# A change to a kernel

A Trainium2 kernel in Tile. Each change is traced through the code before it is run; then its result is given, and at the end why.

## The inputs

From the reference program:

~~~python
D_MODEL = 1024
BATCH = 1
SEQ = 256
DEPTH = 1
HEAD_DIM = 64
SB_HEADS = 8
MB_HEADS = 8
SB_WIDTH = SB_HEADS * HEAD_DIM
MB_WIDTH = MB_HEADS * HEAD_DIM
SB_QBLOCK = 128
MB_BLOCK = 256
MB_TOPK = 3
MB_QCHUNK = 64
REL_BUCKETS = 32
REL_MAX_DIST = 128
IN_WIDTH = 3 * SB_WIDTH + 3 * MB_WIDTH + 2 * D_MODEL
N_EXPERTS = 64
N_GROUPS = 8
TOPK_GROUPS = 4
TOPK_EXPERTS = 8
EXPERT_FF = 256
SHARED_FF = 256
ROUTED_SCALE = 2.5
MOE_ROW_BLOCK = 256
N_MOD = 6
EPS = 1e-6
NEG = -1e30
D_CONV = D_MODEL
CONV_WIDTH = 3
MLA_HEADS = 8
QK_NOPE = 128
QK_ROPE = 64
V_HEAD = 128
Q_LORA = 256
KV_LORA = 128
ROPE_THETA = 10000.0
Q_BLOCK = 128
MEM_LEN = 256
MEM_HEADS = 4
MEM_HEAD_DIM = D_MODEL // MEM_HEADS
N_EXPERTS_2 = 16
EXPERT_FF_2 = 1024
CAPACITY_FACTOR = 2
IN_COLS = 3 * D_CONV + Q_LORA + KV_LORA + QK_ROPE + 2 * D_MODEL
_drawn_inputs = setup_inputs
def setup_inputs(seed=0):
    out = dict(first_inputs(seed))
    for name, value in second_inputs(seed + 1).items():
        if name != "x":
            out[name + "_2"] = value
    return out
def setup_inputs(seed=0):
    import zlib
    import numpy as np
    out = dict(_drawn_inputs(seed))
    spreads = {}
    factors = {'norm_mix_g_2': 2.917,
     'conv_b_2': 4.249,
     'q_norm_g_2': 8.0,
     'kv_norm_g_2': 8.0,
     'b_gate_2': 8.0,
     'norm_mem_g_2': 8.0,
     'norm_memkv_g_2': 8.0,
     'norm_moe_g_2': 10.209,
     'norm_final_g_2': 8.031}
    for name, (base, spread) in spreads.items():
        noise = np.random.default_rng([zlib.crc32(name.encode()), seed]).standard_normal(out[name].shape)
        drawn = base * np.exp(spread * noise) if base else spread * noise
        out[name] = __import__('jax').numpy.asarray(drawn.astype(out[name].dtype))
    for name, factor in factors.items():
        out[name] = (out[name] * factor).astype(out[name].dtype)
    return out
~~~

## The kernel

This version passes the check below. Parts that the changes do not touch are left out, as marked.

~~~python
import math
from collections import deque
from contextlib import ExitStack, nullcontext
import numpy as np
import concourse.bass as bass
import concourse.tile as tile
from concourse import mybir
from concourse.masks import make_identity
F32 = mybir.dt.float32
F32R = mybir.dt.float32r
BF16 = mybir.dt.bfloat16
I32 = mybir.dt.int32
AF = mybir.ActivationFunctionType
ALU = mybir.AluOpType
AX = mybir.AxisListType.X
PSUM = bass.MemoryType.PSUM
DRAM = bass.MemoryType.DRAM
P = 128
T = 256
D = 1024
KD = D // P
# ... lines 22 to 38 stand in the diff
            out.append(g)
    return out
GROUP_PAIRS = _group_pairs()
TAP = None
def tap(nc, name, ap):
    if TAP is not None and name in TAP:
        nc.sync.dma_start(TAP[name], ap)
def body(tc, I, out):
    nc = tc.nc
    ctx = ExitStack()
    const = ctx.enter_context(tc.tile_pool(name="const", bufs=1))
    dram = ctx.enter_context(tc.tile_pool(name="dram", bufs=1, space=DRAM))
# ... lines 51 to 54 left out
    def bank(tag="d"):
        return banks["pool"].tile([P, 512], F32, name="ps_" + tag, tag=tag, bufs=banks["bufs"][tag])
    def big(slot, shape, dt, name):
        return const.tile(shape, dt, name=name, tag=f"m{slot}")
# ... lines 59 to 65 left out
    lanes = deque()
    def ring_tile():
        w = big(lanes[0], [P, 2048], F32, "w")
        lanes.rotate(-1)
        return w
    def add_lanes(*ids):
        lanes.extend(ids)
    def drop_lanes(*ids):
        for i in ids:
            lanes.remove(i)
    def load(src):
        w = ring_tile()
        w = w[:, :src.shape[-1]]
        nc.sync.dma_start(w, src)
        return w
    def cload(name, shape, dt=F32, eng=None):
        t = const.tile(shape, dt, name="c_" + name)
        (eng or nc.scalar).dma_start(t, I[name])
        return t
    vec = cload("vec", list(I["vec"].shape), eng=nc.sync)
    xT = big(0, [P, KD, T], F32, "xT")
    def col(name, n):
        o = VEC[name]
        return vec[:, o:o + n]
    ident = const.tile([P, P], F32, name="ident")
    make_identity(nc, ident)
# ... lines 92 to 96 left out
    nc.vector.tensor_add(ident2, ident[:, :64], ident[:, 64:])
    ident32 = const.tile([P, 32], F32, name="ident32")
    nc.vector.tensor_add(ident32, ident2[:, :32], ident2[:, 32:])
    iota = col("iota", P)
    iotac = col("iotac", 1)
    slotc = lambda n: col("iotac" if n == 1 else f"slot{n}", 1)
    own = lambda n: col(f"own{n}", 2 * n)
    before = const.tile([P, T], BF16, name="before")
    nc.gpsimd.memset(before, 1.0)
    nc.gpsimd.affine_select(out=before, in_=before, pattern=[[1, T]], base=0, channel_multiplier=-1,
                            compare_op=ALU.is_gt, fill=0.0)
    after = const.tile([64, 64], F32, name="after")
    nc.gpsimd.memset(after, 1.0)
    nc.gpsimd.affine_select(out=after, in_=after, pattern=[[-1, 64]], base=0, channel_multiplier=1,
                            compare_op=ALU.is_gt, fill=0.0)
# ... lines 112 to 114 left out
    def squares(pool, acc, src, ks, scale=None, eng=None):
        for k in ks:
            sq = acc if k == 0 else pool.tile([P, T], F32, name="sq", tag="t1", bufs=5)
            last = nc.scalar.activation(sq, src[:, k], AF.Square, scale=1.0 if scale is None else scale[:, k:k + 1])
            if k:
                (eng or nc.gpsimd).tensor_add(acc, acc, sq)
        return last
    def token_sums(acc):
        ps = bank("t")
# ... lines 124 to 126 left out
    def rsqrt_of(pool, ms, width, after=None):
# ... lines 128 to 138 left out
        nc.scalar.activation(y, y, AF.Exp, scale=-0.5)
# ... lines 140 to 146 left out
        ps = bank(tag)
# ... lines 148 to 151 left out
    def order(late, early):
        tc.add_manual_dep(late.ins, early.ins.name,
# ... lines 154 to 167 left out
    def split(src, hi, lo, eng=nc.vector):
# ... lines 169 to 195 left out
        def chunk(self, w, nk, ncols, eng=nc.vector):
# ... lines 197 to 226 left out
    mem_k = big(1, [P, KD, T], F32, "mem_k")
# ... lines 228 to 237 left out
    def ada(ps, u, first, last, pair):
        for half in range(2):
            w = load(I["w_ada"][2 * pair + half]).rearrange("p (k n) -> p k n", k=4)
            for j in range(4):
                mm = nc.tensor.matmul(ps[32 * j:32 * j + 32], scz[:, 4 * half + j, 31 - u:63 - u], w[:, j],
# ... lines 243 to 254 left out
    hm = big(2, [P, KD, T], F32, "hm")
# ... lines 256 to 270 left out
    rmc = const.tile([P, 2], F32, name="rmc")
# ... lines 272 to 296 left out
    for i in range(4):
        mm = ada(ps_a, i, i == 0, i == 3, i)
# ... lines 299 to 305 left out
    bias = big(11, [P, 8, 256], F32, "bias")
    for i in range(4):
        ps = bank("t")
# ... lines 309 to 323 left out
    caprow = const.tile([1, 64], F32, name="caprow")
    nc.gpsimd.dma_start(caprow, I["caprow"])
    qk = {}
    for nm, slot in (("sb", 3), ("mb", 4)):
# ... lines 328 to 375 left out
    def scores(lhs, rhs, n, i0, l0, nl, r0, nr, stop=True):
# ... lines 377 to 383 left out
    def softplus(ps, nq, name):
# ... lines 385 to 387 left out
        nc.scalar.activation(t, t, AF.Exp, scale=-1.0)
        nc.scalar.activation(t, t, AF.Ln, bias=1.0)
        sp = (keep() if nq == P else spl()).rearrange("p (h q) -> p h q", q=nq)
        nc.vector.scalar_tensor_tensor(sp.rearrange("p h q -> p (h q)"), f, 0.0, t, op0=ALU.max, op1=ALU.add)
        nc.gpsimd.affine_select(out=sp, in_=sp, pattern=[[0, 512 // nq], [1, nq]], base=0, channel_multiplier=-1,
                                compare_op=ALU.is_gt, fill=0.0)
        return sp
    def stick(ps, nq):
        a = (keep() if nq == P else aTs()).rearrange("p (h q) -> p h q", q=nq)
        nc.scalar.activation(a, ps, AF.Exp)
        nc.gpsimd.affine_select(out=a, in_=a, pattern=[[0, 512 // nq], [1, nq]], base=0, channel_multiplier=-1,
                                compare_op=ALU.is_gt, fill=0.0)
        return a
    def av(nm, v, j, a0, a1):
        ps = bank("t").rearrange("p (a t) -> p a t", a=2)
# ... lines 403 to 429 left out
    def mb_p(n, i0, qb):
        nk = P * (qb + 1)
        pss = scores(qk["q_mb"], qk["k_mb"], n, i0, qb * P, P, 0, nk)
        ps_ = []
        for r in range(2):
            s = pa.tile([P, n, nk], F32, name="mb_s", tag="t512", bufs=3)
            nc.vector.tensor_add(s, pss[r], bias[:, 2 * i0 + r:2 * (i0 + n - 1) + r + 1:2, T - nk:])
            m = pa.tile([P, n], F32, name="mb_m", tag="mbm", bufs=4)
            nc.vector.reduce_max(m, s, axis=AX)
            nc.vector.tensor_scalar(m, m, -1.0, 0.0, op0=ALU.mult, op1=ALU.add)
            l = pa.tile([P, n], F32, name="mb_l", tag="mbl", bufs=4)
            for i in range(n):
                nc.scalar.activation(s[:, i], s[:, i], AF.Exp, bias=m[:, i:i + 1], accum_out=l[:, i:i + 1])
            nc.vector.reciprocal(l, l)
            p = (keep() if nk == P else spl()).rearrange("p (h q) -> p h q", h=n)
            for i in range(n):
                nc.gpsimd.tensor_scalar(p[:, i], s[:, i], l[:, i:i + 1], 0.0, op0=ALU.mult, op1=ALU.add)
            ps_.append(p)
# ... lines 448 to 450 left out
    for j in range(2):
        p1 = mb_p(2, 2 * j, 1)
        a0 = []
        for r in range(2):
            ps = bank("t").rearrange("p (h q) -> p h q", h=2)
            for i in range(2):
                nc.tensor.transpose(ps[:, i, :P], p0[r][:, 2 * j + i], ident)
                nc.tensor.transpose(ps[:, i, P:], p1[r][:, i, :P], ident)
            a = aTs().rearrange("p (h q) -> p h q", h=2)
            nc.vector.tensor_copy(a, ps)
            a0.append(a)
        ps = bank("t").rearrange("p (h q) -> p h q", h=4)
        for r in range(2):
            for i in range(2):
                nc.tensor.transpose(ps[:, 2 * r + i], p1[r][:, i, P:], ident)
# ... lines 466 to 472 stand in the diff
        g_chunk(sg_sb[:, 2 * c:2 * c + 2], c, raw=True)
        more_ada()
    nc.scalar.activation(sg_sb, sg_sb, AF.Sigmoid)
    ada_cols(ps_a2, 4, 8)
    A2 = const.tile([P, KD], F32, name="A2")
    nc.vector.scalar_tensor_tensor(A2, mod[:, 4], 1.0, col("norm2_g", KD), op0=ALU.add, op1=ALU.mult)
    B2 = mod[:, 3]
    ps = bank("t")
# ... lines 481 to 494 left out
    for c in range(2):
        gts = []
        for u in range(2):
            gts.append(gmb().rearrange("p (a t) -> p a t", a=2))
# ... lines 499 to 505 left out
    b2row = big(6, [P, D], F32, "b2row")
    for q in range(2):
        ps = bank("t")
        for k in range(4):
            nc.tensor.matmul(ps[:, k * P:(k + 1) * P], B2[:, 4 * q + k:4 * q + k + 1].to_broadcast([P, P]), ident,
                             start=True, stop=True)
        nc.vector.tensor_copy(b2row[:, q * 512:(q + 1) * 512], ps)
    hx = big(7, [P, KD, T + 1], F32, "hx")
    nc.vector.tensor_copy(hx[:, :, T], B2)
    h2 = hx[:, :, :T]
    acc = pa.tile([P, T], F32, name="acc", tag="acc", bufs=2)
    ps_lg = bank("s")
    for c in range(4):
        def ev_x(j, ps):
            for a in range(2):
                k = 2 * c + a
                nc.vector.scalar_tensor_tensor(xT[:, k], ps[:, a], mod[:, 2, k:k + 1], xT[:, k],
                                               op0=ALU.mult, op1=ALU.add)
        SP.feat(I["w_out"][c], m_hi, m_lo, 256, KD, ev_x)
        squares(pa, acc, xT, (2 * c, 2 * c + 1), eng=nc.vector if c == 3 else nc.gpsimd)
        for k in (2 * c, 2 * c + 1):
            r = 64 * (k % 2)
            nc.tensor.matmul(ps_lg[r:r + 64, :T], wra[:, k], xT[:, k], start=(k < 2), stop=(k >= KD - 2),
# ... lines 529 to 538 stand in the diff
    lgT = pa.tile([P, T], F32, name="lgT")
    nc.vector.tensor_copy(lgT, ps_lg[:, :T])
    ps = bank("t").rearrange("p (b e) -> p b e", b=2)
    score = const.tile([P, 2, 64], F32, name="score")
    for b in range(2):
        nc.tensor.matmul(ps[:, b, :64], lgT[:, b * P:(b + 1) * P], ident2, start=True, stop=True)
        nc.vector.scalar_tensor_tensor(score[:, b], ps[:, b, :64], r2[:, b:b + 1], b0, op0=ALU.mult, op1=ALU.add)
    r2row = rows(const.tile([P, T], F32, name="r2row"), r2)
    b1.close()
    b2 = ExitStack()
    open_banks(b2, "b2", d=1, t=2, g=1, u=1, y=2, c=1)
# ... lines 550 to 562 stand in the diff
    for b in range(2):
        for q in range(2):
            s = slice(q * 512, (q + 1) * 512)
            t = pe.tile([P, 512], F32, name="htt", tag="yy")
            nc.scalar.activation(t, raws[2 * b + q], AF.Copy, scale=r2c[:, b:b + 1])
# ... lines 568 to 589 left out
    nc.vector.tensor_scalar(gn, gm, 1.0, -NEG, op0=ALU.subtract, op1=ALU.mult)
# ... lines 591 to 603 left out
    nc.vector.tensor_copy(selb, sel)
    cc = pm.tile([64, 1], F32, name="cc")
    ps = bank("t").rearrange("p (u e) -> p u e", u=2)
    for b in range(2):
# ... lines 608 to 616 stand in the diff
    nc.vector.tensor_scalar(same, crow, cc, 0.0, op0=ALU.is_equal, op1=ALU.add)
    nc.vector.tensor_mul(same, same, after)
    nc.vector.tensor_add(gtr, gtr, same)
    pos = pm.tile([64, 1], F32, name="pos")
    nc.vector.reduce_sum(pos, gtr, axis=AX)
    perm = pm.tile([64, 64], F32, name="perm")
    nc.vector.tensor_scalar(perm, iota[:64, :64], pos, 0.0, op0=ALU.is_equal, op1=ALU.add)
    permb = pm.tile([64, 64], BF16, name="permb")
    nc.vector.tensor_copy(permb, perm)
    ec = pm.tile([64, 2, 32], F32, name="ec")
    nc.vector.tensor_copy(ec[:, 0], iotac[:64].to_broadcast([64, 32]))
    nc.vector.tensor_copy(ec[:, 1], cc.to_broadcast([64, 32]))
    ps = bank("t").rearrange("p (u n) -> p u n", u=2)
    for u in range(2):
        idx_pe = nc.tensor.matmul(ps[:32, u, :64], ec[:, u], perm, start=True, stop=True)
# ... lines 632 to 637 left out
    ws = pm.tile([P, 2], F32, name="ws")
    nc.vector.reduce_sum(ws, wt, axis=AX)
    nc.vector.reciprocal(ws, ws)
    for b in range(2):
        nc.vector.tensor_scalar(wt[:, b], wt[:, b], ws[:, b:b + 1], 2.5, op0=ALU.mult, op1=ALU.mult)
    ps = bank("t")
    nc.tensor.matmul(ps[:64, :T], selb[:, 0], before, start=True, stop=False)
    nc.tensor.matmul(ps[:64, P:T], selb[:, 1], before[:, :P], start=False, stop=True)
    ps2 = bank("t").rearrange("p (u t) -> p u t", u=2)
# ... lines 647 to 652 stand in the diff
    rkT = pm.tile([64, T], F32, name="rkT")
    nc.vector.scalar_tensor_tensor(rkT, ps[:64, :T], 1.0, selT, op0=ALU.add, op1=ALU.mult)
    nc.vector.tensor_scalar(rkT, rkT, 1.0, 0.0, op0=ALU.subtract, op1=ALU.add)
    rkTb = pm.tile([64, T], BF16, name="rkTb")
    nc.vector.tensor_copy(rkTb, rkT)
    over = pm.tile([1, 64], F32, name="over")
    nc.vector.tensor_tensor(over, cso, caprow, op=ALU.is_gt)
    flag = pm.tile([1, 1], F32, name="flag")
    nc.vector.reduce_max(flag, over, axis=AX)
    flagi = pm.tile([1, 1], I32, name="flagi")
    nc.vector.tensor_copy(flagi, flag)
# ... lines 664 to 732 stand in the diff
        src = tensor[bass.ds(reg, 1)] if half is None else tensor[bass.ds(reg, 1), half]
        issued.append(nc.sync.dma_start(w, src.rearrange("e p n -> p (e n)")).ins)
# ... lines 735 to 741 stand in the diff
            cap = P // n
            for b in range(2):
                g_dve[:] = [nc.vector.tensor_tensor(
                    G[:, b, g].rearrange("p (e s) -> p e s", e=n),
                    iota[:, None, :cap].to_broadcast([P, n, cap]),
                    rkS[:, b, i0:i0 + n, None].to_broadcast([P, n, cap]), op=ALU.is_equal)]
        return G
    def expert_pair(groups, G):
        xg = big(xgs[0], [P, KD, 2 * P], F32, "xg")
        xgs.rotate(1)
# ... lines 752 to 759 left out
            nc.scalar.copy(xg[:, 2 * q:2 * q + 2], ps)
        for g, (i0, n) in enumerate(groups):
            expert_group(i0, n, G[:, :, g], xg[:, :, g * P:(g + 1) * P])
    def expert_group(i0, n, G, xg):
# ... lines 764 to 770 stand in the diff
        ps = bank("t")
        for j in range(n):
            c = permb[:, i0 + j:i0 + j + 1]
            nc.tensor.matmul(ps[cap * j:cap * (j + 1), :T],
# ... lines 775 to 777 left out
        nc.vector.tensor_scalar(S, ps[:, :T], slotc(n), 0.0, op0=ALU.is_equal, op1=ALU.add)
        ps = bank("t")
        for b in range(2):
            nc.tensor.matmul(ps[:, :2 * n], G[:, b], wS[:, b, i0:i0 + n].rearrange("p e u -> p (e u)"),
                             start=(b == 0), stop=(b == 1))
        wsl = pe.tile([P, 1], F32, name="wsl", tag="wsl")
        if n > 1:
            wm = pe.tile([P, 2 * n], F32, name="wm", tag="wm")
            nc.vector.tensor_mul(wm, ps[:, :2 * n], own(n))
            nc.vector.reduce_sum(wsl, wm, axis=AX)
        else:
# ... lines 789 to 803 stand in the diff
        nc.vector.scalar_tensor_tensor(act, pg[:, 256:], wsl, sl, op0=ALU.mult, op1=ALU.mult)
        pt = bank("t")
        for f in range(2):
# ... lines 807 to 813 stand in the diff
        for h in range(2):
            py = bank("y")
            for f in range(2):
                for j in range(n):
                    nc.tensor.matmul(py[cap * j:cap * (j + 1)], aT[:, f, cap * j:cap * (j + 1)],
                                     wd[j][:, f, h * 512:(h + 1) * 512], start=(f == 0), stop=(f == 1), **tp(j))
            split(py, yh[:, h * 512:(h + 1) * 512], yl[:, h * 512:(h + 1) * 512])
        for q in range(KD // 2):
# ... lines 822 to 826 left out
            if i0 == GROUP_PAIRS[0][0][0]:
                nc.vector.tensor_copy(y1[:, 2 * q:2 * q + 2], ps)
            else:
                nc.vector.tensor_add(y1[:, 2 * q:2 * q + 2], ps, y1[:, 2 * q:2 * q + 2])
    G = slots(GROUP_PAIRS[0])
# ... lines 832 to 859 stand in the diff
        h2 = big(xgs[0], [P, KD, T], F32, "h2")
        for k in range(KD):
            nc.vector.scalar_tensor_tensor(h2[:, k], xT[:, k], A2[:, k:k + 1], r2row, op0=ALU.mult, op1=ALU.mult)
            nc.scalar.activation(h2[:, k], h2[:, k], AF.Identity, bias=B2[:, k:k + 1])
        with tc.For_i(0, 64, 1) as e:
            wc = pe.tile([P, 2], F32, name="wc", tag="wsl2")
            nc.sync.dma_start(wc, wov_d[bass.ds(e, 1)].rearrange("e (b p) -> p (e b)", p=P))
            ws = [eload(I["w_gu"], e, half).rearrange("p (k n) -> p k n", k=4) for half in range(2)]
            wd = eload(I["w_down_e"], e, None).rearrange("p (f n) -> p f n", f=2)
            aT = pe.tile([P, 2, T], F32, name="aTf", tag="yy")
            for b in range(2):
                pg = bank("u")
                for k in range(KD):
                    nc.tensor.matmul(pg, h2[:, k, b * P:(b + 1) * P], ws[k // 4][:, k % 4],
                                     start=(k == 0), stop=(k == KD - 1))
                sl = pe.tile([P, 256], F32, name="slf", tag="sl")
                nc.scalar.activation(sl, pg[:, :256], AF.Silu)
                act = pe.tile([P, 256], F32, name="actf", tag="act")
                nc.vector.scalar_tensor_tensor(act, pg[:, 256:], wc[:, b:b + 1], sl, op0=ALU.mult, op1=ALU.mult)
                pt = bank("t").rearrange("p (f s) -> p f s", f=2)
                for f in range(2):
                    nc.tensor.transpose(pt[:, f, :P], act[:, f * P:(f + 1) * P], ident)
                nc.vector.tensor_copy(aT[:, :, b * P:(b + 1) * P], pt[:, :, :P])
            for q in range(KD // 2):
                ps = bank("c").rearrange("p (a t) -> p a t", a=2)
                for a in range(2):
                    k = 2 * q + a
                    for f in range(2):
                        nc.tensor.matmul(ps[:, a], wd[:, f, k * P:(k + 1) * P], aT[:, f], start=(f == 0),
                                         stop=(f == 1))
                nc.vector.tensor_add(y1[:, 2 * q:2 * q + 2], ps, y1[:, 2 * q:2 * q + 2])
    del issued[:]
    for gp in GROUP_PAIRS[FB:]:
        expert_pair(gp, slots(gp))
    tap(nc, "y1", y1)
# ... lines 895 to 901 stand in the diff
    nc.gpsimd.dma_start(cos2, I["cos"])
    sin2 = pb.tile([P, T], F32, name="sin2")
    nc.gpsimd.dma_start(sin2, I["sin"])
    fg = col("final_g", KD)
    fgm = pb.tile([P, KD], F32, name="fgm")
    nc.vector.tensor_mul(fgm, fg, col("norm_mix_g", KD))
    h_hi = big(8, [P, KD, T], F32R, "h_hi")
    h_lo = big(9, [P, KD, T], F32R, "h_lo")
    def scaled_split(k, g):
        nc.scalar.activation(h_hi[:, k], xT[:, k], AF.Copy, scale=g[:, k:k + 1])
        nc.vector.scalar_tensor_tensor(h_lo[:, k], xT[:, k], g[:, k:k + 1], h_hi.bitcast(F32)[:, k],
                                       op0=ALU.mult, op1=ALU.subtract)
    for k in range(KD):
        nc.vector.scalar_tensor_tensor(xT[:, k], y1[:, k], mod[:, 5, k:k + 1], xT[:, k], op0=ALU.mult, op1=ALU.add)
        scaled_split(k, fgm)
    acc, acc2 = [pb.tile([P, T], F32, name="acc", tag="acc", bufs=2) for _ in range(2)]
    squares(pb, acc, xT, range(KD))
    last = squares(pb, acc2, xT, range(KD), scale=fg, eng=nc.vector)
    r1 = rsqrt_of(pb, token_sums(acc), D, last)
    m2 = pb.tile([P, 2], F32, name="m2")
    nc.vector.tensor_mul(m2, r1, r1)
    nc.vector.tensor_mul(m2, m2, token_sums(acc2))
    r12 = rsqrt_of(pb, m2, D)
# ... lines 925 to 953 left out
    def conv():
        for c in range(4):
# ... lines 956 to 959 left out
            def ev_v(j, ps):
# ... lines 961 to 963 left out
                for a in range(2):
                    k = 2 * c + a
                    cw = lambda u: col("conv_w", 24)[:, 8 * u + k:8 * u + k + 1]
                    y = yc[:, a]
                    nc.scalar.activation(y, vp[:, a, 1:T + 1], AF.Identity, scale=cw(1),
                                         bias=col("conv_b", KD)[:, k:k + 1])
                    nc.vector.scalar_tensor_tensor(y, vp[:, a, 0:T], cw(0), y, op0=ALU.mult, op1=ALU.add)
                    nc.vector.scalar_tensor_tensor(y, vp[:, a, 2:T + 2], cw(2), y, op0=ALU.mult, op1=ALU.add)
# ... lines 972 to 977 left out
            yield
            SP.feat(I["w_in2"][8 + c], h_hi, h_lo, 256, KD, ev_v)
            yield
            SP.feat(I["w_in2"][4 + c], h_hi, h_lo, 256, KD, ev_gb)
            yield
    cv = conv()
    for _ in range(2):
        next(cv)
    def low_norm(src, g, nk, width, into):
        r = rstd_of(pb, src, nk, width)
        for k in range(nk):
            hk = pb.tile([P, T], F32, name="hk", tag="t1", bufs=5)
            nc.vector.scalar_tensor_tensor(hk, src[:, k], g[:, k:k + 1], r, op0=ALU.mult, op1=ALU.mult)
# ... lines 991 to 993 left out
    cq_hi, cq_lo = low_norm(cq, col("q_norm_g", 2), 2, 256, (low[:, 0:2], low[:, 2:4]))
    ck_hi, ck_lo = low_norm(ckv, col("kv_norm_g", 1), 1, 128, (low[:, 4:5], low[:, 5:6]))
    next(cv)
# ... lines 997 to 999 left out
    v_ml = big(13, [P, 2, D], F32, "v_ml")
# ... lines 1001 to 1003 left out
    wk = load(I["w_ukv"])
# ... lines 1005 to 1010 left out
    def softmax(pool, ps, scale):
        m = pool.tile([P, 2], F32, name="sm_m", tag="smm", bufs=4)
        nc.vector.reduce_max(m, ps, axis=AX)
        nc.vector.tensor_scalar(m, m, -scale, 0.0, op0=ALU.mult, op1=ALU.add)
        l = pool.tile([P, 2], F32, name="sm_l", tag="sml", bufs=4)
        p = tsm().rearrange("p (b n) -> p b n", b=2)
        for b in range(2):
            nc.scalar.activation(p[:, b], ps[:, b], AF.Exp, bias=m[:, b:b + 1], scale=scale,
                                 accum_out=l[:, b:b + 1])
        nc.vector.reciprocal(l, l)
        for b in range(2):
            nc.gpsimd.tensor_scalar(p[:, b], p[:, b], l[:, b:b + 1], 0.0, op0=ALU.mult, op1=ALU.add)
        return p
    def flipped(p):
        pt = bank("t").rearrange("p (c q) -> p c q", c=2)
        for c in range(2):
            for b in range(2):
                nc.tensor.transpose(pt[:, c, b * P:(b + 1) * P], p[:, b, c * P:(c + 1) * P], ident)
# ... lines 1029 to 1031 left out
    for h in range(8):
        ps = bank("s").rearrange("p (b n) -> p b n", b=2)
# ... lines 1034 to 1038 left out
        next(cv, None)
# ... lines 1040 to 1044 left out
    for _ in cv:
        pass
    r1r = rows(pb.tile([P, T], F32, name="r1r"), r1)
    for k in range(KD):
        nc.vector.scalar_tensor_tensor(xT[:, k], xT[:, k], fg[:, k:k + 1], r1r, op0=ALU.mult, op1=ALU.mult)
    tap(nc, "xmid", xT)
# ... lines 1051 to 1056 stand in the diff
        def ev_sg(dst, c0):
            def f(j, ps):
                nc.vector.tensor_mul(dst, ps, rb)
                for a in range(2):
                    nc.scalar.activation(dst[:, a], dst[:, a], AF.Sigmoid,
                                         bias=col("b_gate", 16)[:, c0 + a:c0 + a + 1])
# ... lines 1063 to 1073 left out
    add_lanes(7, 20)
# ... lines 1075 to 1077 left out
    for c in range(4):
        def ev(j, ps):
            nc.vector.tensor_add(xT[:, 2 * c:2 * c + 2], ps, xT[:, 2 * c:2 * c + 2])
            for k in (2 * c, 2 * c + 1):
                scaled_split(k, col("norm_mem_g", KD))
# ... lines 1083 to 1085 left out
    add_lanes(11, 12)
    rm = rsqrt_of(pb, token_sums(acc), D, last)
# ... lines 1088 to 1091 left out
    def mem_scores(h):
        ps = bank("s").rearrange("p (b n) -> p b n", b=2)
        for b in range(2):
            for u in range(2):
                nc.tensor.matmul(ps[:, b], qm[:, 2 * h + u, b * P:(b + 1) * P], mem_k[:, 2 * h + u],
                                 start=(u == 0), stop=(u == 1))
        return softmax(pb, ps, 1.0 / 16.0)
    def mem_out(h, p):
        a = flipped(p)
        po = bank("t").rearrange("p (u q) -> p u q", u=2)
        for u in range(2):
            for c in range(2):
                nc.tensor.matmul(po[:, u], mem_v[:, c, (2 * h + u) * P:(2 * h + u + 1) * P], a[:, c],
# ... lines 1105 to 1123 left out
    for c in range(4):
# ... lines 1125 to 1127 left out
        squares(pb, acc, xT, (2 * c, 2 * c + 1), eng=nc.vector if c == 3 else nc.gpsimd)
        for k in (2 * c, 2 * c + 1):
            nc.scalar.activation(h3[:, k], xT[:, k], AF.Copy, scale=col("norm_moe_g", KD)[:, k:k + 1])
# ... lines 1131 to 1135 left out
    nc.vector.tensor_copy(r3, rsqrt_of(pb, token_sums(acc), D))
# ... lines 1137 to 1140 left out
    ps = bank("t").rearrange("p (b e) -> p b e", b=2)
# ... lines 1142 to 1148 left out
    pm = b4.enter_context(tc.tile_pool(name="pm2", bufs=1))
# ... lines 1150 to 1152 left out
    nc.vector.reduce_max(mx, lg2, axis=AX)
# ... lines 1154 to 1161 left out
    ps = bank("t")
# ... lines 1163 to 1185 left out
    ps = bank("t").rearrange("p (b e) -> p b e", b=2)
# ... lines 1187 to 1190 left out
    G = big(15, [P, 2, E2, C2E], F32R, "G2")
# ... lines 1192 to 1198 left out
    ps = bank("t").rearrange("p (q n) -> p q n", q=4)
# ... lines 1200 to 1207 left out
    nc.vector.reduce_sum(wqs, wq, axis=AX)
    ps = bank("t").rearrange("p (e q) -> p e q", e=4)
# ... lines 1210 to 1229 left out
        ps = bank("g")
# ... lines 1231 to 1237 left out
        ps = bank("t")
# ... lines 1239 to 1259 left out
        py = bank("y")
# ... lines 1261 to 1284 left out
    r = rstd_of(pm, xT, KD, D, table=True, fast=True)
    of = big(10, [P, KD, T], F32, "of")
    for k in range(KD):
        nc.vector.scalar_tensor_tensor(of[:, k], xT[:, k], col("norm_final_g", KD)[:, k:k + 1], r,
                                       op0=ALU.mult, op1=ALU.mult)
# ... lines 1290 to 1297 left out
def _chunks(w, nk, ncols, pmajor):
    n = w.shape[1]
    w = w.reshape(P, nk, n) if pmajor else w.reshape(nk, P, n).transpose(1, 0, 2)
    return np.ascontiguousarray(
        w.reshape(P, nk, n // ncols, ncols).transpose(2, 0, 1, 3).reshape(n // ncols, P, nk * ncols))
def _t5_tables():
    dist = 255 - np.arange(384)
    n = np.maximum(dist, 0)
    nf = np.maximum(n, 1).astype(np.float32)
    large = 16 + (np.log(nf / np.float32(16)) / np.float32(math.log(8.0)) * np.float32(16)).astype(np.int32)
    b = np.where(n < 16, n, np.minimum(large, 31))
    oneh = (b[None, :] == np.arange(32)[:, None]) & (dist >= 0)[None, :]
    mask = np.where(dist >= 0, 0.0, NEG).astype(np.float32)
    return oneh.astype(np.float32), np.ascontiguousarray(np.broadcast_to(mask, (8, 384)))
def _rope_tables():
    inv = 1.0 / (np.float32(10000.0) ** (np.arange(0, 64, 2, dtype=np.float32) / np.float32(64)))
    ang = inv.astype(np.float32)[:, None] * np.arange(T, dtype=np.float32)[None]
    c, s = np.cos(ang), np.sin(ang)
    return (np.ascontiguousarray(np.concatenate([c, c, c, c]).astype(np.float32)),
            np.ascontiguousarray(np.concatenate([-s, s, -s, s]).astype(np.float32)))
def layout(inp):
    g = {k: np.asarray(v) for k, v in inp.items()}
    o = {}
    o["xT"] = np.ascontiguousarray(g["x"][0].T).reshape(P, KD, T)
    cols = []
    def addv(name, a):
        VEC[name] = sum(c.shape[1] for c in cols)
        cols.append(a)
    addv("c", g["c"][0].reshape(P, KD))
    addv("b_ada", g["b_ada"][0].reshape(6, P, KD).transpose(1, 0, 2).reshape(P, 48))
    for nm in ("norm1_g", "norm2_g"):
        addv(nm, g[nm][0].reshape(P, KD))
    addv("final_g", g["final_g"].reshape(P, KD))
    for nm in ("norm_mix_g", "norm_mem_g", "norm_memkv_g", "norm_moe_g"):
        addv(nm, g[nm + "_2"][0].reshape(P, KD))
    addv("norm_final_g", g["norm_final_g_2"].reshape(P, KD))
    addv("q_norm_g", g["q_norm_g_2"][0].reshape(2, P).T)
    addv("kv_norm_g", g["kv_norm_g_2"][0].reshape(1, P).T)
    addv("conv_w", g["conv_w_2"][0].reshape(24, P).T)
    addv("conv_b", g["conv_b_2"][0].reshape(KD, P).T)
    addv("b_gate", g["b_gate_2"][0].reshape(16, P).T)
    o["memT"] = np.ascontiguousarray(g["mem_2"][0].T).reshape(P, KD, T)
    w2 = g["w_in_2"][0]
    w2 = np.concatenate([w2[:, :3520], w2[:, 3456:3520], w2[:, 3520:]], axis=1)
# ... lines 1342 to 1349 left out
    o["w_ukv"] = np.ascontiguousarray(ukv.transpose(0, 2, 1, 3)).reshape(P, 2048)
    o["cos"], o["sin"] = _rope_tables()
    o["w_mem_q"] = _chunks(g["w_mem_q_2"][0], KD, 256, True)
    o["w_mem_kv"] = _chunks(g["w_mem_kv_2"][0], KD, 256, True)
    o["w_mem_out"] = _chunks(_perm_out(g["w_mem_out_2"][0]), KD, 256, False)
    o["w_router2"] = np.ascontiguousarray(g["w_router_2"][0].reshape(P, KD, 16))
    gu = np.stack([g["w_exp_gate_2"][0].reshape(16, P, KD, 4, 256), g["w_exp_up_2"][0].reshape(16, P, KD, 4, 256)],
                  axis=4)
    o["w_gu2"] = np.ascontiguousarray(gu.transpose(0, 2, 1, 3, 4, 5)).reshape(16, KD, P, 2048)
    o["w_down2"] = np.ascontiguousarray(
        _perm_out(g["w_exp_down_2"][0]).reshape(16, 4, 2, P, D).transpose(0, 1, 3, 2, 4)).reshape(16, 4, P, 2 * D)
    pidx = np.arange(P)
    addv("iotac", pidx[:, None].astype(np.float32))
    for n in (2, 4):
        cap = P // n
# ... lines 1365 to 1372 stand in the diff
    o["w_gu"] = np.ascontiguousarray(
        gu.reshape(N_EXP, P, 2, 4, 512).transpose(0, 2, 1, 3, 4)).reshape(N_EXP, 2, P, 2048)
    o["w_down_e"] = np.ascontiguousarray(
        _perm_out(g["w_down_e"][0]).reshape(N_EXP, 2, P, D).transpose(0, 2, 1, 3)).reshape(N_EXP, P, 2 * D)
# ... lines 1377 to 1382 stand in the diff
    o["w_ada"] = np.ascontiguousarray(wa).reshape(24, P, 2048)
    o["w_in"] = _chunks(g["w_in"][0], KD, 256, True)
    o["w_branch_sb"] = _chunks(g["w_branch_sb"][0], 4, 512, False)
    o["w_branch_mb"] = _chunks(g["w_branch_mb"][0], 4, 512, False)
    o["w_out"] = _chunks(_perm_out(g["w_out"][0]), KD, 256, False)
    oneh, dmask = _t5_tables()
    o["t5"] = np.zeros((32, 776), np.float32)
# ... lines 1390 to 1393 left out
def kernel(**inputs):
    import concourse.bacc as bacc
    from concourse.bass_utils import run_bass_kernel_spmd
    nc = bacc.Bacc("TRN2", target_bir_lowering=False, num_devices=1)
    arrays = {k: np.ascontiguousarray(v) for k, v in layout(inputs).items()}
# ... lines 1399 to 1405 left out
    return np.ascontiguousarray(y.reshape(D, T).T)[None]
~~~

## The check

Each version is built for the chip and then run in the instruction-level simulator with its race detector on. The run must end, and the outputs must be finite and agree with the reference within bounds. A version can fail by a data race, a semaphore race, a deadlock, NaN or inf, wrong values, a read of memory that it has not written, or a refusal by the build. The simulator fills memory that was never written with NaN and refuses most reads of bytes that still belong to an earlier tile. Tile gives a tile its slot at its first write; tiles of one tag take their slots in the order in which the code first writes them, while other ready work may be reordered; a deadlock over slots is found when the kernel is built.

## Change 1, to the kernel above

~~~diff
--- before.py
+++ after.py
@@ -22,17 +22,18 @@
 EPS = 1e-6
 NEG = -1e30
 FB = 9
+FILL = {1: (0,), 2: (1, 0), 4: (1,)}
 N_EXP = 64
-N1, N2 = 4, 36
+NF, N1, N2 = 2, 4, 34
 CAP1, CAP2, CAP4 = 128, 64, 32
 def _group_pairs():
-    s = [(i, 1) for i in range(N1)]
-    p = [(N1 + 2 * i, 2) for i in range(N2 // 2)]
-    q = [(N1 + N2 + 4 * i, 4) for i in range((N_EXP - N1 - N2) // 4)]
+    s = [(NF + i, 1) for i in range(N1)]
+    p = [(0, NF)] + [(NF + N1 + 2 * i, 2) for i in range(N2 // 2)]
+    q = [(NF + N1 + N2 + 4 * i, 4) for i in range((N_EXP - NF - N1 - N2) // 4)]
     out = []
     while s or p or q:
         g = []
-        for lst in (p, p) if len(out) < 4 or (len(p) > 2 and len(out) % 2) or not q else (q, s if s else p):
+        for lst in (p, p) if len(out) < 4 or not q or (len(out) % 2 and len(p) - 2 >= len(q) - len(s)) else (q, s or p):
             if lst:
                 g.append(lst.pop(0))
         if g:
@@ -466,7 +467,9 @@
         a1 = aTs().rearrange("p (h q) -> p h q", h=4)
         nc.vector.tensor_copy(a1, ps)
         av("mb", v_mb, j, a0, [a1[:, 2 * r:2 * r + 2] for r in range(2)])
-    add_lanes(10, 12, 13)
+    mem_kd = dram.tile([P, KD, T], F32, name="mem_kd")
+    nc.sync.dma_start(mem_kd, mem_k)
+    add_lanes(10, 12, 13, 1)
     gmb = quarters(11, "gmb")
     sg_sb = big(7, [P, KD, T], F32, "sg_sb")
     for c in range(4):
@@ -529,10 +532,21 @@
                              tile_position=(0, r))
             nc.scalar.activation(h2[:, k], xT[:, k], AF.Copy, scale=A2[:, k:k + 1])
     tap(nc, "x1", xT)
-    drop_lanes(10, 12, 13)
-    wv = [big(10 + c, [P, 2048], F32, "wv") for c in range(4)]
-    for c in range(4):
-        nc.sync.dma_start(wv[c], I["w_mem_kv"][4 + c])
+    drop_lanes(10)
+    wide = deque((10, 11, 16))
+    extra = deque([I["w_mem_kv"][4 + c] for c in range(4)] + [I["w_up_sh"], I["w_down_sh"]])
+    parked = deque()
+    def park(eng=nc.gpsimd):
+        if extra:
+            w = big(wide[0], [P, 2048], F32, "wx")
+            wide.rotate(-1)
+            eng.dma_start(w, extra.popleft())
+            parked.append(w)
+    for _ in range(2):
+        park(nc.sync)
+    shg = load(I["w_gate_sh"])
+    fixed = [load(I["w_gu"][e, u]) for u in range(2) for e in range(NF)] + [load(I["w_down_e"][e]) for e in range(NF)]
+    park(nc.sync)
     r2 = rsqrt_of(pa, token_sums(acc), D, sig_last[0])
     r2c = const.tile([P, 2], F32, name="r2c")
     nc.gpsimd.tensor_copy(r2c, r2)
@@ -550,13 +564,75 @@
     pm = b2.enter_context(tc.tile_pool(name="pm", bufs=1))
     pe = b2.enter_context(tc.tile_pool(name="pe", bufs=2))
     y1 = big(6, [P, KD, T], F32, "y1")
+    sgl = pm.tile([P, 2, T], F32, name="sgl")
+    sgb = pm.tile([P, 2, 2], F32, name="sgb")
+    def shared(ps, w, a):
+        w = w.rearrange("p (k n) -> p k n", k=KD)
+        for k in range(KD):
+            nc.tensor.matmul(ps[:, :T + 1], w[:, k, a * P:(a + 1) * P], hx[:, k], start=(k == 0), stop=(k == KD - 1))
+            yield
+    def shared_act(u, a, ps):
+        b = sgb[:, u, a:a + 1]
+        nc.vector.tensor_copy(b, ps[:, T:T + 1])
+        t = pe.tile([P, T], F32, name="sgt", tag="act")
+        nc.vector.tensor_mul(t, ps[:, :T], r2row)
+        if u == 0:
+            nc.scalar.activation(sgl[:, a], t, AF.Silu, bias=b)
+        else:
+            nc.vector.scalar_tensor_tensor(sgl[:, a], t, b, sgl[:, a], op0=ALU.add, op1=ALU.mult)
+    mem_v = None
+    def values():
+        nonlocal mem_v
+        mem_v = big(5, [P, 2, D], F32, "mem_v")
+        for c in range(4):
+            w = parked.popleft().rearrange("p (k n) -> p k n", k=KD)
+            for b in range(2):
+                ps = bank("d")
+                for k in range(KD):
+                    nc.tensor.matmul(ps[:, :256], hm[:, k, b * P:(b + 1) * P], w[:, k], start=(k == 0),
+                                     stop=(k == KD - 1))
+                    if k < KD - 1:
+                        yield
+                nc.scalar.activation(mem_v[:, b, 256 * c:256 * c + 256], ps[:, :256], AF.Copy, scale=rmc[:, b:b + 1])
+                if b == 0:
+                    yield
+            yield park
+    def shared_down():
+        w = parked.popleft().rearrange("p (f n) -> p f n", f=2)
+        for j in range(4):
+            ps = bank("d").rearrange("p (a t) -> p a t", a=2)
+            for a in range(2):
+                o = (2 * j + a) * P
+                for f in range(2):
+                    nc.tensor.matmul(ps[:, a], w[:, f, o:o + P], sgl[:, f], start=(f == 0), stop=(f == 1))
+                    yield
+            nc.vector.tensor_add(y1[:, 2 * j:2 * j + 2], ps, y1[:, 2 * j:2 * j + 2])
+    def pieces():
+        for a in range(2):
+            yield from shared(gate[a], shg, a)
+        yield from values()
+        w = parked.popleft()
+        for a in range(2):
+            ps = bank("d")
+            yield from shared(ps, w, a)
+            shared_act(1, a, ps)
+        yield from shared_down()
+    gate = [bank("y") for _ in range(2)]
+    todo = pieces()
+    def fill(after, n=1):
+        for _ in range(n):
+            with tc.issue_after(after.ins):
+                then = next(todo, None)
+            if then:
+                then()
     raws = []
     for b in range(2):
         for q in range(2):
             ps = bank("cdug"[2 * b + q])
             for k in range(4):
-                nc.tensor.transpose(ps[:, k * P:(k + 1) * P], h2[:, 4 * q + k, b * P:(b + 1) * P], ident)
+                raw_pe = nc.tensor.transpose(ps[:, k * P:(k + 1) * P], h2[:, 4 * q + k, b * P:(b + 1) * P], ident)
             raws.append(ps)
+    fill(raw_pe, 5)
     score_act = nc.scalar.activation(score, score, AF.Sigmoid)
     ht_hi = big(8, [P, 2, D], F32R, "ht_hi")
     ht_lo = big(9, [P, 2, D], F32R, "ht_lo")
@@ -608,9 +684,10 @@
         nc.tensor.matmul(ps[:64, 0, :64], onesb[:, :64], selb[:, b], start=(b == 0), stop=(b == 1))
     for b in range(2):
         count_pe = nc.tensor.matmul(ps[:64, 1, :1], selb[:, b], onesb[:, :1], start=(b == 0), stop=(b == 1))
-    nc.vector.tensor_copy(cc, ps[:64, 1, :1])
+    fill(count_pe, 5)
+    nc.vector.tensor_add(cc, ps[:64, 1, :1], col("first_c", 1)[:64])
     crow = pm.tile([64, 64], F32, name="crow")
-    nc.vector.tensor_copy(crow, ps[:64, 0, :64])
+    nc.vector.tensor_add(crow, ps[:64, 0, :64], col("first_r", 64)[:64])
     gtr = pm.tile([64, 64], F32, name="gtr")
     nc.vector.tensor_scalar(gtr, crow, cc, 0.0, op0=ALU.is_gt, op1=ALU.add)
     same = pm.tile([64, 64], F32, name="same")
@@ -647,6 +724,7 @@
     for b in range(2):
         nc.tensor.transpose(ps2[:64, 0, b * P:(b + 1) * P], sel[:, b], ident)
         rank_pe = nc.tensor.transpose(ps2[:64, 1, b * P:(b + 1) * P], wt[:, b], ident)
+    fill(rank_pe, 4)
     sw = pm.tile([64, 2, T], F32, name="sw")
     nc.vector.tensor_copy(sw, ps2[:64])
     selT, wT = sw[:, 0], sw[:, 1]
@@ -664,69 +742,24 @@
     ps = bank("t").rearrange("p (u b n) -> p u b n", u=2, b=2)
     for b in range(2):
         nc.tensor.matmul(ps[:, 0, b, :64], rkT[:, b * P:(b + 1) * P], perm, start=True, stop=True)
-        nc.tensor.matmul(ps[:, 1, b, :64], wT[:, b * P:(b + 1) * P], perm, start=True, stop=True)
+        last_pe = nc.tensor.matmul(ps[:, 1, b, :64], wT[:, b * P:(b + 1) * P], perm, start=True, stop=True)
+    fill(last_pe, 6)
     rkS = pm.tile([P, 2, 64], F32, name="rkS")
     nc.vector.tensor_copy(rkS, ps[:, 0, :, :64])
     wS = pm.tile([P, 2, 64, 2], F32R, name="wS")
     nc.scalar.copy(wS[:, :, :, 0], ps[:, 1, :, :64])
     nc.vector.tensor_sub(wS[:, :, :, 1], ps[:, 1, :, :64], wS.bitcast(F32)[:, :, :, 0])
     capc = pm.tile([64, 1], F32, name="capc")
-    lt = pm.tile([64, 2], F32, name="lt")
-    nc.vector.tensor_scalar(lt[:, 0:1], pos, float(N1), float(CAP1 - CAP2), op0=ALU.is_lt, op1=ALU.mult)
-    nc.vector.tensor_scalar(lt[:, 1:2], pos, float(N1 + N2), float(CAP2 - CAP4), op0=ALU.is_lt, op1=ALU.mult)
-    nc.vector.tensor_add(capc, lt[:, 0:1], lt[:, 1:2])
+    lt = pm.tile([64, 3], F32, name="lt")
+    nc.vector.tensor_scalar(lt[:, 0:1], pos, float(NF + N1), float(CAP1 - CAP2), op0=ALU.is_lt, op1=ALU.mult)
+    nc.vector.tensor_scalar(lt[:, 1:2], pos, float(NF + N1 + N2), float(CAP2 - CAP4), op0=ALU.is_lt, op1=ALU.mult)
+    nc.vector.tensor_scalar(lt[:, 2:3], pos, float(NF), float(CAP2 - CAP1), op0=ALU.is_lt, op1=ALU.mult)
+    nc.vector.reduce_sum(capc, lt, axis=AX)
     nc.vector.tensor_scalar(capc, capc, float(CAP4), 0.0, op0=ALU.add, op1=ALU.add)
     wov = pm.tile([64, T], F32, name="wov")
     nc.vector.scalar_tensor_tensor(wov, rkT, capc, wT, op0=ALU.is_ge, op1=ALU.mult)
     wov_d = dram.tile([64, T], F32, name="wov_d")
     nc.gpsimd.dma_start(wov_d, wov)
-    sgl = pm.tile([P, 2, T], F32, name="sgl")
-    sgb = pm.tile([P, 2, 2], F32, name="sgb")
-    def shared(ps, u, a):
-        w = shw[u].rearrange("p (k n) -> p k n", k=KD)
-        for k in range(KD):
-            nc.tensor.matmul(ps[:, :T + 1], w[:, k, a * P:(a + 1) * P], hx[:, k], start=(k == 0), stop=(k == KD - 1))
-            yield
-    def shared_act(u, a, ps):
-        b = sgb[:, u, a:a + 1]
-        nc.vector.tensor_copy(b, ps[:, T:T + 1])
-        t = pe.tile([P, T], F32, name="sgt", tag="act")
-        nc.vector.tensor_mul(t, ps[:, :T], r2row)
-        if u == 0:
-            nc.scalar.activation(sgl[:, a], t, AF.Silu, bias=b)
-        else:
-            nc.vector.scalar_tensor_tensor(sgl[:, a], t, b, sgl[:, a], op0=ALU.add, op1=ALU.mult)
-    shw = [load(I["w_gate_sh"])]
-    gate = [bank("y") for _ in range(2)]
-    list(shared(gate[0], 0, 0))
-    with tc.issue_after(rank_pe.ins):
-        list(shared(gate[1], 0, 1))
-    mem_v = None
-    def values():
-        nonlocal mem_v
-        mem_v = big(5, [P, 2, D], F32, "mem_v")
-        for c in range(4):
-            w = wv[c].rearrange("p (k n) -> p k n", k=KD)
-            for b in range(2):
-                ps = bank("d")
-                for k in range(KD):
-                    nc.tensor.matmul(ps[:, :256], hm[:, k, b * P:(b + 1) * P], w[:, k], start=(k == 0),
-                                     stop=(k == KD - 1))
-                    if k < KD - 1:
-                        yield
-                nc.scalar.activation(mem_v[:, b, 256 * c:256 * c + 256], ps[:, :256], AF.Copy, scale=rmc[:, b:b + 1])
-                yield
-    def shared_down():
-        w = shw[2].rearrange("p (f n) -> p f n", f=2)
-        for j in range(4):
-            ps = bank("d").rearrange("p (a t) -> p a t", a=2)
-            for a in range(2):
-                o = (2 * j + a) * P
-                for f in range(2):
-                    nc.tensor.matmul(ps[:, a], w[:, f, o:o + P], sgl[:, f], start=(f == 0), stop=(f == 1))
-                    yield
-            nc.vector.tensor_add(y1[:, 2 * j:2 * j + 2], ps, y1[:, 2 * j:2 * j + 2])
-    add_lanes(16)
     xgs, yys = deque((3, 4)), deque((14, 15))
     def eload(tensor, reg, half):
         w = ring_tile()
@@ -735,7 +768,6 @@
         return w
     issued = []
     g_dve = []
-    todo = iter(())
     def slots(groups):
         G = pe.tile([P, 2, 2, P], F32R, name="G", tag="G")
         for g, (i0, n) in enumerate(groups):
@@ -764,7 +796,7 @@
         cap = P // n
         tp = lambda j: dict(tile_position=(0, cap * j)) if n > 1 else {}
         regs, first = [], []
-        for j in range(n):
+        for j in range(n if i0 else 0):
             with tc.issue_after(issued[-8]) if len(issued) >= 8 else nullcontext():
                 regs.append(nc.sync.value_load(idx[0:1, i0 + j:i0 + j + 1], min_val=0, max_val=63))
             first.append(eload(I["w_gu"], regs[j], 0))
@@ -789,15 +821,17 @@
             nc.vector.reduce_sum(wsl, ps[:, :2], axis=AX)
         pg = bank("u")
         for half in range(2):
-            ws = [w.rearrange("p (k n) -> p k n", k=4)
-                  for w in (first if half == 0 else [eload(I["w_gu"], r, 1) for r in regs])]
+            if i0 == 0:
+                ws = fixed[NF * half:NF * half + NF]
+            else:
+                ws = first if half == 0 else [eload(I["w_gu"], r, 1) for r in regs]
+            ws = [w.rearrange("p (k n) -> p k n", k=4) for w in ws]
             for k in range(4):
                 for j in range(n):
                     mm = nc.tensor.matmul(pg[cap * j:cap * (j + 1)], xg[:, 4 * half + k, cap * j:cap * (j + 1)],
                                      ws[j][:, k], start=(half == 0 and k == 0), stop=(half == 1 and k == 3),
                                      **tp(j))
-                with tc.issue_after(mm.ins):
-                    next(todo, None)
+                fill(mm, FILL[n][k % len(FILL[n])])
         sl = pe.tile([P, 256], F32, name="sl", tag="sl")
         nc.scalar.activation(sl, pg[:, :256], AF.Silu)
         act = pe.tile([P, 256], F32, name="act", tag="act")
@@ -807,7 +841,8 @@
             nc.tensor.transpose(pt[:, f * P:(f + 1) * P], act[:, f * P:(f + 1) * P], ident)
         aT = pe.tile([P, 2, P], F32, name="aT2", tag="aT2")
         nc.scalar.copy(aT.rearrange("p f s -> p (f s)"), pt[:, :256])
-        wd = [eload(I["w_down_e"], r, None).rearrange("p (f n) -> p f n", f=2) for r in regs]
+        wd = fixed[2 * NF:] if i0 == 0 else [eload(I["w_down_e"], r, None) for r in regs]
+        wd = [w.rearrange("p (f n) -> p f n", f=2) for w in wd]
         yy = big(yys[0], [P, 2, D], F32R, "yy")
         yys.rotate(1)
         yh, yl = yy[:, 0], yy[:, 1]
@@ -832,28 +867,16 @@
     with tc.issue_after(g_dve[0].ins):
         for a in range(2):
             shared_act(0, a, gate[a])
-    free = {2: (12,), 3: (13, 2), 4: (10,), 5: (11,)}
-    def pieces():
-        yield from values()
-        for a in range(2):
-            ps = bank("d")
-            yield from shared(ps, 1, a)
-            shared_act(1, a, ps)
-        yield from shared_down()
-    todo = pieces()
-    add_lanes(4, 15)
+    free = {3: (2, 10), 4: (11, 7), 5: (16,)}
+    lanes.extendleft((15, 4))
     for i, gp in enumerate(GROUP_PAIRS[:FB]):
         expert_pair(gp, G)
         if i == 0:
             drop_lanes(4, 15)
-        if i < 2:
-            shw.append(big(10 + i, [P, 2048], F32, "shw"))
-            nc.sync.dma_start(shw[-1], I[("w_up_sh", "w_down_sh")[i]])
         add_lanes(*free.get(i, ()))
         if i + 1 < FB:
             G = slots(GROUP_PAIRS[i + 1])
-    for _ in todo:
-        pass
+    print('left', len(list(todo)))
     todo = iter(())
     fl = nc.values_load(flagi[0:1, 0:1], min_val=0, max_val=1)
     with tc.If(fl > 0):
@@ -895,7 +918,7 @@
     b2.close()
     b3 = ExitStack()
     open_banks(b3, "b3", d=2, s=3, t=3)
-    drop_lanes(2, 10, 11, 12, 13, 20)
+    drop_lanes(1, 2, 7, 10, 11, 12, 13, 20)
     SP = Split(3, 4, 14)
     pb = b3.enter_context(tc.tile_pool(name="pb", bufs=1))
     cos2 = pb.tile([P, T], F32, name="cos2")
@@ -1051,6 +1074,8 @@
     m_hi = big(11, [P, KD, T], F32R, "m_hi")
     m_lo = big(12, [P, KD, T], F32R, "m_lo")
     add_lanes(13)
+    mem_k = big(1, [P, KD, T], F32, "mem_k")
+    nc.sync.dma_start(mem_k, mem_kd)
     for c in range(4):
         s = slice(2 * c, 2 * c + 2)
         gc_, gm_ = [t512().rearrange("p (a t) -> p a t", a=2) for _ in range(2)]
@@ -1365,8 +1390,10 @@
         addv(f"slot{n}", (pidx % cap)[:, None].astype(np.float32))
         addv(f"own{n}", (pidx[:, None] // cap == np.arange(2 * n)[None] // 2).astype(np.float32))
     addv("iota", np.broadcast_to(np.arange(P, dtype=np.float32), (P, P)))
-    caps = np.where(np.arange(64) < N1, CAP1, np.where(np.arange(64) < N1 + N2, CAP2, CAP4))
-    o["caprow"] = caps.astype(np.float32)[None]
+    e = np.arange(64)
+    first = np.where(e < NF, 1000 * (NF - e), 0).astype(np.float32)
+    caps = np.where(e < NF, CAP2, np.where(e < NF + N1, CAP1, np.where(e < NF + N1 + N2, CAP2, CAP4)))
+    o["caprow"] = (first + caps).astype(np.float32)[None]
     o["w_router"] = g["w_router"][0].reshape(P, KD, N_EXP)
     o["router_bias"] = g["router_bias"]
     gu = np.concatenate([g["w_gate_e"][0], g["w_up_e"][0]], axis=-1)
@@ -1377,6 +1404,10 @@
     o["w_gate_sh"] = _chunks(g["w_gate_sh"][0], KD, 256, True)[0]
     o["w_up_sh"] = _chunks(g["w_up_sh"][0], KD, 256, True)[0]
     o["w_down_sh"] = _chunks(_perm_out(g["w_down_sh"][0]), 2, D, False)[0]
+    e = np.arange(P)
+    first = np.where(e < NF, 1000 * (NF - e), 0).astype(np.float32)
+    addv("first_c", first[:, None])
+    addv("first_r", np.broadcast_to(first[:64], (P, 64)))
     o["vec"] = np.ascontiguousarray(np.concatenate(cols, axis=1))
     wa = g["w_ada"][0].reshape(D, 6, P, KD).swapaxes(-1, -2).reshape(D, 6 * D)
     wa = wa.reshape(P, 2, 4, 12, 512).transpose(3, 1, 0, 2, 4)
~~~

### Trace

1. Hunks in order.
 - `FILL`, `NF, N1, N2 = 2, 4, 34`: expert groups re-cut, and `GROUP_PAIRS` with them.
 - `mem_kd`: mem_k goes to DRAM, and slot 1 becomes a lane.
 - `wv` loads become `park` over slots 10, 11, 16; `shg` and six `fixed` tiles go through the ring.
 - `shared`, `values`, `shared_down`, `pieces` move up, and `fill` is new; the `gate` banks "y" are taken there.
 - `fill` after raw_pe 5, count_pe 5, rank_pe 4, last_pe 6.
 - cc and crow gain `first_c`/`first_r`; `lt` grows to 3 columns.
 - `expert_group`: fixed weights when i0 == 0; the fill rate follows `FILL`.
 - `free = {3: (2, 10), 4: (11, 7), 5: (16,)}`; `lanes.extendleft((15, 4))`.
 - b3 drops lanes 1 and 7 too; mem_k is reloaded into slot 1; host tables and caprow change.

2. Does the ordering put experts 0 and 1 first? The boosts are 2000 and 1000, and counts are at most 256, so `gtr` gives pos 0 to expert 0 and pos 1 to expert 1. caprow adds the same boosts: 2000 + 64 against 2000 + count. capc for pos < 2 is 32 + 96 − 32·... by terms: pos<6 adds 64, pos<40 adds 32, pos<2 adds −64, plus 32, giving 64 = CAP2. For pos 2 to 5 it is 128, and for 6 to 39 it is 64. This is consistent. `addv("first_c")` and `addv("first_r")` come before `o["vec"]`, so both columns exist. The values are exact in fp32.

3. Which pairs result? s has 4 groups, p has 1 + 17 = 18, q has 24/4 = 6. The first four entries are (p, p), with pair 0 = [(0,2), (6,2)]. Entry 4: q and s. Entry 5: len(p) − 2 = 8 ≥ 5 − 3, so (p, p). Entry 6 is q, s; 7 is p, p; 8 is q, s. `GROUP_PAIRS[0][0][0]` is 0, so y1 is copied before anything adds to it.

4. Are parked weights consumed in order? Three parks fill slots 10, 11, 16 with w_mem_kv[4], [5], [6]. The `yield park` after c = 0 puts w_mem_kv[7] in slot 10; after c = 1, w_up_sh goes in 11; after c = 2, w_down_sh in 16. Each replaced tile has had its last matmul by then. `parked.popleft()` always finds an entry. This part holds.

5. Do shg and the fixed tiles survive in the ring? They take seven lanes. The initial lane list stands in lines left out; only 10, 12, 13 and 1 are printed as added, and 10 is dropped again. No printed ring load falls between them and group 0, and `extendleft` makes slots 4 and 15 the next two loads. Whether seven lanes exist cannot be settled here.

6. How long is `pieces()`? Each `shared` yields 8 times, so the gate halves take 16. In `values`, each c yields 7 + 1 for b = 0 and 7 + 1 for b = 1, 16 in all, hence 64 for four chunks. The up halves take 16, and shared_down 4·2·2 = 16. The total is 112. Cumulative ends: gate 16, values 80, up 96, down 112.

7. Is gate complete before `shared_act(0, a, gate[a])`? The early fills sum to 5 + 5 + 4 + 6 = 20, which is past 16. The last gate matmul is traced on the 16th step, so this closes. Four matmuls of `values` are also out.

8. How many steps do the expert pairs make? `fill(mm, FILL[n][k % len(FILL[n])])` stands at the k level, outside `for j`. For n = 2, k = 0..3 gives 1, 0, 1, 0, so 2 per half and 4 per group. For n = 4 it is 8 per group; for n = 1 none. Pairs 0 to 3 add 8 each: 28, 36, 44, 52. Pair 4 (q, s) reaches 60, pair 5 68, pair 6 76, pair 7 84, pair 8 92. The tail `print('left', len(list(todo)))` would drain 20.

9. What does `free` need? After i = 3 it adds lanes 2 and 10. Slot 2 holds `hm`, read as `hm[:, k, b * P:(b + 1) * P]` throughout `values`, which needs 80 steps. Only 52 are done: 16 + 36 means c = 2 is four steps in. Slot 10 holds w_mem_kv[7], whose reads belong to c = 3, not begun. For comparison, the old code took 16 steps a pair, 64 after i = 3, exactly the 64 of its `values`, so its release of slot 2 matched.

10. Is slot 2 really rewritten before step 80? Pair 4 makes 4 + 4 + 4 loads for its quad and 1 + 1 + 1 for its single, 15 loads; pair 5 makes 12, pair 6 15. `ring_tile` takes `lanes[0]` and rotates, so over these 42 loads the ring reaches slot 2 well before pair 7, where step 80 falls. With about nine lanes that is already in pair 4.

11. What follows? The new "w" in tag m2 gets its slot only when hm is released, and that release depends on every hm reader, including the ones traced later. Those matmuls stand under `tc.issue_after(after.ins)` on mm of pairs up to 7. A pair 7 mm writes `pg = bank("u")`, one buffer (`u=1`), so it needs pair 4's pg finished, which needs the weight loaded into slot 2. That load waits for hm. The cycle is closed whatever the order of ready work. Slot 10 repeats it with w_mem_kv[7].

12. Do later lanes share it? After i = 4, at 60 steps, lanes 11 and 7 are added while w_up_sh and `hx` await steps 81 to 96. After i = 5, at 68, slot 16 awaits w_down_sh, steps 97 to 112. These have the same shape.

13. mem_k: the store to `mem_kd` precedes the first lane use of slot 1; lanes 1 and 7 are dropped before b3, and the reload reads the tracked DRAM tile. Nothing fails there on the printed lines.

14. Weighing: the fill rate is too low for the lane releases of slots 2 and 10. The cycle does not depend on the schedule and should be met while slots are assigned at build. Data outcomes come only after that. A deadlock is forecast.

Verdict before the run: it deadlocks (chance of passing: 4 in 100).

### Result

The version deadlocked.

~~~text
DeadlockException: Deadlock detected!
Tile wx_4446 (needed by I-4447, InstDMACopy from kernel.py::543) is waiting for a slot of tag 'm16' of pool 'const' (bufs=1); all of that tag's slots are held by wx_2746.
Tile G_4614 (needed by I-4615, InstTensorTensor from kernel.py::776) is waiting for a slot of tag 'G' (without tag= or offset=, a tile's tag is its name) of pool 'pe' (bufs=2); all of that tag's slots are held by G_4046, G_4342.
Tile w_4178 (needed by I-4179, InstDMACopy from kernel.py::767) is waiting for a slot of tag 'm2' of pool 'const' (bufs=1); all of that tag's slots are held by hm_97.
If the tiles on a line above must be live at the same time, raise bufs= for their tag or give some of them another tag.
  line 1433, in kernel: with tile.TileContext(nc) as tc:
~~~

## Trying a fix

Steps 8 to 11 found it: w_4178, refused tag m2 by hm_97, is pair 4's load in slot 2. G_4614 and wx_4446 queue behind that cycle. Steps 9 and 12 need 80, 96 and 112 by pairs 3, 4 and 5; `FILL` must supply them without delaying `free`.

~~~diff
--- before.py
+++ after.py
@@ -23,5 +23,5 @@
 NEG = -1e30
 FB = 9
-FILL = {1: (0,), 2: (1, 0), 4: (1,)}
+FILL = {1: (0,), 2: (1,), 4: (2,)}
 N_EXP = 64
 NF, N1, N2 = 2, 4, 34
~~~

Pairs 0 to 3 now make 16 steps each, so the trace stands at 84 after pair 3, 100 after pair 4 and 116 after pair 5. Every reader of slots 2, 10, 11, 7 and 16 is traced before its lane is released. The remaining risk is in left-out lines, the initial lanes and other users of bank `d`, and in the reordered experts' numbers. Chance of passing: 84 in 100.

The patched version passed the check.

The run confirms that 84, 100 and 116 steps suffice for the releases after pairs 3, 4 and 5; it was not run on a chip. The patch cures the fault. It gives up the halved pace in two-expert groups and puts two filler steps behind each k of a four-expert group. `free` still releases by trip count, with four steps to spare each time, so a later change of `FILL` or of the early fills has to be counted against it.

## Why change 1 failed

The build's message and the code give the rule: at `bufs=1` a slot returns only after its last reader, and a reader traced after the request cannot be waited for if it depends on that request. Before the change the filler made 16 steps a pair, so the chunks of `values()` were all traced when slot 2 became a lane.

On a chip. The build stops while the instructions are being ordered, so no program exists and nothing reaches a chip.

On a chip. The build stops while the instructions are being ordered, so no program exists and nothing reaches a chip.

The trace in hindsight. Steps 8 to 11 decided it: 52 steps done when lanes 2 and 10 are added, 80 needed. The counts recompute: 112 steps, 20 early, 92 after pair 8, 42 loads.

One false phrase, step 13: "lanes 1 and 7 are dropped before b3"; `drop_lanes` stands after `open_banks(b3, ...)`.

Step 11 closes the cycle through `bank("u")`; the message lists no wait for a bank, so that link rests on the code. Its "weight loaded into slot 2" may be a gate/up or a down tile, which is not printed. "About nine lanes" in step 10 is a guess. Step 2 leans on left-out `cso`.

The pass of the patched version shows that step 5's lane doubt did no harm there, and bears out step 13's reading of `mem_k`. Step 12's early releases are gone there: with 100 steps after pair 4 and 116 after pair 5, lanes 11 and 7 follow step 96, and lane 16 follows step 112.

To carry over. When filler work is re-paced against a loop that frees buffers at fixed trips, count the filler steps completed at each release, and check that the last reader of every released slot is already traced, or does not depend on the tile that takes the slot next.
